# A change to a kernel

A Trainium2 kernel in raw Bass. Each change is traced through the code before it is run; then its result is given, and at the end why.

## The inputs

From the reference program:

~~~python
D_MODEL = 1024
BATCH = 1
SEQ = 512
DEPTH = 1
DEC_BATCH = 8
DEC_SEQ = 1
PAST_LEN = 2048
PAGE_SIZE = 128
N_META = 16
GLA_HEADS = 4
GLA_DK = 64
GLA_DV = 128
GLA_LOWRANK = 16
GLA_GATE_TAU = 16.0
GLA_CHUNK = 64
SWA_HEADS = 8
SWA_KV_HEADS = 2
SWA_HEAD_DIM = 64
SWA_GROUP = SWA_HEADS // SWA_KV_HEADS
WINDOW = 128
SWA_BLOCK = 128
NUM_BUCKETS = 32
MAX_DISTANCE = 128
N_EXPERTS = 32
TOP_K = 4
D_FF = 1024
SWIGLU_ALPHA = 1.702
SWIGLU_LIMIT = 7.0
MOE_BLOCK = 128
RMS_EPS = 1e-6
GLA_QK = GLA_HEADS * GLA_DK
GLA_V = GLA_HEADS * GLA_DV
SWA_Q = SWA_HEADS * SWA_HEAD_DIM
SWA_KV = SWA_KV_HEADS * SWA_HEAD_DIM
MIX_WIDTH = GLA_V + SWA_Q
IN_SIZES = (GLA_QK, GLA_QK, GLA_V, GLA_V, GLA_LOWRANK, SWA_Q, SWA_KV, SWA_KV)
D_IN = GLA_QK * 2 + GLA_V * 2 + GLA_LOWRANK + SWA_Q + SWA_KV * 2
kernel_name = "hymba_gla_swa_sink_moe_step"
_drawn_inputs = setup_inputs
def setup_inputs(seed: int = 0) -> dict:
    key = jax.random.key(seed)
    ks = iter(jax.random.split(key, 32))
    f32 = jnp.float32
    def nrm(shape, scale=1.0):
        return jax.random.normal(next(ks), shape, f32) * scale
    def gain(shape):
        return 1.0 + nrm(shape, 0.1)
    return {
        "x_prompt": nrm((BATCH, SEQ, D_MODEL)),
        "x_sample": nrm((DEC_BATCH, DEC_SEQ, D_MODEL)),
        "state_gla": nrm((DEPTH, DEC_BATCH, GLA_HEADS, GLA_DK, GLA_DV)),
        "cache_swa_k": nrm((DEPTH, DEC_BATCH, WINDOW, SWA_KV_HEADS, SWA_HEAD_DIM)),
        "cache_swa_v": nrm((DEPTH, DEC_BATCH, WINDOW, SWA_KV_HEADS, SWA_HEAD_DIM)),
        "meta_tokens": nrm((N_META, D_MODEL)),
        "rel_bias_table": nrm((NUM_BUCKETS, SWA_HEADS), 0.5),
        "g_mix": gain((DEPTH, D_MODEL)),
        "w_in": nrm((DEPTH, D_MODEL, D_IN), D_MODEL ** -0.5),
        "w_a_up": nrm((DEPTH, GLA_LOWRANK, GLA_QK), GLA_LOWRANK ** -0.5),
        "b_a": nrm((DEPTH, GLA_QK), 0.1),
        "g_gla_out": gain((DEPTH, GLA_DV)),
        "g_swa_out": gain((DEPTH, SWA_Q)),
        "attn_sinks": nrm((DEPTH, SWA_HEADS), 0.5),
        "w_out": nrm((DEPTH, MIX_WIDTH, D_MODEL), MIX_WIDTH ** -0.5),
        "g_ffn": gain((DEPTH, D_MODEL)),
        "w_router": nrm((DEPTH, D_MODEL, N_EXPERTS), D_MODEL ** -0.5),
        "b_router": nrm((DEPTH, N_EXPERTS), 0.01),
        "w_up": nrm((DEPTH, N_EXPERTS, D_MODEL, 2 * D_FF), D_MODEL ** -0.5),
        "b_up": nrm((DEPTH, N_EXPERTS, 2 * D_FF), 0.01),
        "w_down": nrm((DEPTH, N_EXPERTS, D_FF, D_MODEL), D_FF ** -0.5),
        "b_down": nrm((DEPTH, N_EXPERTS, D_MODEL), 0.01),
        "g_final": gain((D_MODEL,)),
    }
def setup_inputs(seed=0):
    import zlib
    import numpy as np
    out = dict(_drawn_inputs(seed))
    spreads = {}
    factors = {'attn_sinks': 8.0, 'b_up': 8.0, 'b_down': 8.0}
    for name, (base, spread) in spreads.items():
        noise = np.random.default_rng([zlib.crc32(name.encode()), seed]).standard_normal(out[name].shape)
        drawn = base * np.exp(spread * noise) if base else spread * noise
        out[name] = jnp.asarray(drawn.astype(out[name].dtype))
    for name, factor in factors.items():
        out[name] = (out[name] * factor).astype(out[name].dtype)
    return out
~~~

## The kernel

This version passes the check below. Parts that the changes do not touch are left out, as marked.

~~~python
import math
from contextlib import ExitStack
import concourse.bass as bass
from concourse import mybir
F32 = mybir.dt.float32
F32R = mybir.dt.float32r
BF16 = mybir.dt.bfloat16
I32 = mybir.dt.int32
U32 = mybir.dt.uint32
ALU = mybir.AluOpType
ACT = mybir.ActivationFunctionType
AX = mybir.AxisListType.X
# ... lines 13 to 15 left out
SEQ, META, NS = 512, 16, 8
SMALL = META + NS
PT = SEQ // P
NTILE = PT + 1
T = SMALL + SEQ
HALF = T // 2
TOK = SEQ + NS
GH, DK, DV, LOWRANK, CHUNK = 4, 64, 128, 16, 64
QH, KVH, HD, WIN = 8, 2, 64, 128
# ... lines 25 to 43 left out
HF = D // 2
# ... lines 45 to 47 left out
def moe_layer(nc, x_prompt, x_sample, state_gla, cache_k, cache_v, meta, bias_tab, g_mix, w_in, w_a_up, b_a,
# ... lines 49 to 55 left out
    rows = [SMALL] + [P] * PT
    cols = [(0, SMALL)] + [(SMALL + P * i, SMALL + P * (i + 1)) for i in range(PT)]
    with ExitStack() as ctx:
# ... lines 59 to 110 left out
        y_last = R("y_last", [P, HF])
        g_final_bc = R("g_final_bc", [P, D])
        t_sq = R("t_sq", [P, D])
        t_diag = R("t_diag", [P, NTILE, 2, P])
# ... lines 115 to 121 left out
        t_hitT = R("t_hitT", [P, NTILE, P])
        T_UNITS = [None, (0, 1), (5, 6), (9, 10), (2, 11)]
        assert all(u in SLOT[:UPU] for pair in T_UNITS[1:] for u in pair)
        def slot_pair(t, i):
            return t_small[:, 2 * i:2 * i + 2, :] if t == 0 else raw[:, T_UNITS[t][i], :].rearrange("p (k n) -> p k n", k=2)
# ... lines 127 to 169 left out
        before = R("before", [P, P], BF16)
# ... lines 171 to 236 left out
        ps = ctx.enter_context(nc.psum_tensor("ps", [P, 8, 512], F32))
# ... lines 238 to 269 left out
        hits_made, hitT_psum, hitT_copied = parts_made, vec_psum, vec_ready
# ... lines 271 to 275 left out
        xT_ready, x0_psum = sem("xT_ready"), sem("x0_psum")
# ... lines 277 to 281 left out
        t_loaded, t_diags, t_pairs = [sem(f"t_loaded{t}") for t in range(NTILE)], sem("t_diags"), sem("t_pairs")
        t_rest_loaded, T_REST = ld_x, [48] + [32] * PT
        ld_gfinal, t_summed, t_root, t_y, t_stored = sem("ld_gfinal"), sem("t_summed"), sem("t_root"), sem("t_y"), sem("t_stored")
# ... lines 285 to 294 left out
        NROWP = 2 + 3 * PT
# ... lines 296 to 312 left out
        def pair_bank(t):
            return (0, 4, 6, 2, 0)[t]
# ... lines 315 to 331 left out
        def _(pool):
# ... lines 333 to 391 left out
            pool.sem_inc(y_free, 1)
# ... lines 393 to 395 left out
            def gather(b):
# ... lines 397 to 404 left out
                pool.sem_inc(rows_asked, 1)
# ... lines 406 to 408 left out
            def scatter(b, out_idx, y_rows):
                pool.wait_ge(y_ready, b + 2)
                pool.wait_ge(out_idx_ready, b + 1)
                pool.sem_inc(rows_asked, 1)
# ... lines 413 to 424 left out
            with pool.Fori(2, nb) as b:
                gather(b + 2)
                pool.wait_ge(scattered, 16 * b - 16)
                pool.sem_inc(y_free, 1)
# ... lines 429 to 431 left out
        def _(sp):
            def load_up(e, j, cond):
# ... lines 434 to 436 left out
                else:
                    sp.sem_inc(weights_asked, 1)
                    sp.dma_start(raw[:, SLOT[j], :], src, cond=cond).then_inc(landed[j], 16)
            def load_down(e, j, cond):
# ... lines 441 to 443 left out
                else:
                    sp.sem_inc(weights_asked, 1)
# ... lines 446 to 448 left out
            for i in range(PT):
# ... lines 450 to 494 left out
            for t in range(NTILE):
                n, lo = (NS, META) if t == 0 else (P, 0)
                first = SEQ if t == 0 else P * (t - 1)
                if t == PT:
                    sp.wait_ge(mixT_psum, 2)
                    sp.wait_ge(outputs, 4 * 16)
                    load_up(0, 0, None)
                    load_up(0, 1, None)
                    sp.wait_ge(max_ready, PT)
                    load_up(0, 2, None)
                    sp.wait_ge(pv_psum, PT)
                    load_up(0, 3, None)
                    sp.wait_ge(mixT_psum, 2 * NTILE)
                    load_up(0, 4, None)
                    sp.wait_ge(out_psum, NTILE)
                    for j in range(5, UPU):
                        load_up(0, j, None)
                sp.wait_ge(h2_ready, t + 1)
                sp.dma_start(xn_dram[first:first + n, :], h2[lo:lo + n, :]).then_inc(h2_stored, 16)
                if t < PT:
                    sp.dma_start(xr[:], x_prompt[0, P * t:P * t + P, :]).then_inc(ld_xr, 16)
            load_down(0, 0, None)
            load_down(0, 1, None)
            sp.wait_ge(h2_stored, 16 * NTILE)
            sp.wait_ge(caches_stored, 2 * 16)
            sp.wait_ge(lg_psum, NTILE)
            load_down(0, 2, None)
            load_down(0, 3, None)
            sp.wait_ge(table_made, 1)
            nb = block_count(sp)
            e_up, new_up = expert(sp, 1), is_new(sp, 1)
            for j in range(UPU):
                sp.wait_ge(up_used, j + 1)
                load_up(e_up, j, new_up)
            sp.dma_start(g_final_bc[:], g_final.rearrange("(a n) -> a n", a=1).to_broadcast([P, D])).then_inc(ld_gfinal, 16)
            with sp.Fori(2, nb) as b:
                e_up, new_up = expert(sp, b), is_new(sp, b)
                e_dn, new_dn = expert(sp, b - 1), is_new(sp, b - 1)
                for j in range(UPU):
                    sp.wait_ge(up_used, UPU * b + (j + 1 - UPU))
                    load_up(e_up, j, new_up)
                for j in range(DNU):
                    sp.wait_ge(dn_used, DNU * b + (j + 1))
                    load_down(e_dn, j, new_dn)
            e_dn, new_dn = expert(sp, nb - 1), is_new(sp, nb - 1)
            for j in range(DNU):
                sp.wait_ge(dn_used, DNU * nb + (j + 1))
                load_down(e_dn, j, new_dn)
            parts = [(NS, META, SEQ)] + [(P, 0, P * i) for i in range(PT)]
            scattered_rows = scattered_blocks(sp)
# ... lines 545 to 552 stand in the diff
                sp.dma_start(dst, t_x2[t][first_row:first_row + n, :]).then_inc(t_stored, 16)
            sp.wait_ge(t_stored, 16 * NTILE)
        @block.scalar
        def _(act):
            own = Own(act, act_own)
            with nc.allow_non_contiguous_dma(reason="columns of small tables"):
                act.dma_start(tab_sb[:], bias_tab).then_inc(ld_tables, 16)
                act.dma_start(hot_sb[:], bucket_hot).then_inc(ld_tables, 16)
                act.dma_start(vec_rows[0:KT, :], g_mix[0].rearrange("(k p) -> k p", p=P)).then_inc(ld_gmix, 16)
                act.dma_start(vec_rows[KT:KT + GH, :], g_gla[0:1, :].to_broadcast([GH, P])).then_inc(ld_gmix, 16)
                act.dma_start(vec_rows[KT + GH:2 * KT, :], g_swa[0].rearrange("(k p) -> k p", p=P)).then_inc(ld_gmix, 16)
                act.dma_start(vec_rows[2 * KT:NVEC, :], b_a[0].rearrange("(k p) -> k p", p=P)).then_inc(ld_gmix, 16)
            for t in range(NTILE):
                r = rows[t]
                act.wait_ge(x_var, t + 1)
                act.activation(stat[0:r, 5 + t:6 + t], stat[0:r, t:t + 1], ACT.Sqrt).then_inc(x_root, 1)
                act.wait_ge(x_rstd, t + 1)
                act.activation(x_sb[0:r, t, :], x_sb[0:r, t, :], ACT.Copy, scale=stat[0:r, 10 + t:11 + t]).then_inc(hn_ready, 1)
            act.wait_ge(skew_psum, 1)
            for i in range(2):
                own.step(act.activation(skew_src[:, 4 * i:4 * i + 4, P:2 * P], ps[:, i, :].rearrange("p (h x) -> p h x", h=4), ACT.Copy))
            own.step(act.activation(bias_s[:], ps[0:QH, 2, 0:WIN], ACT.Copy))
            own.settle()
            act.sem_inc(skew_filled, 1)
            act.wait_ge(w_a_cleared, 1)
            with nc.allow_non_contiguous_dma(reason="columns of small tables"):
                for i in range(4):
                    act.dma_start(w_a_sb[32 * i:32 * i + LOWRANK, :], w_a_up[0]).then_inc(ld_small, 16)
                act.dma_start(b_row[:], b_router[0:1, :]).then_inc(ld_small, 16)
                act.dma_start(sink_col[:], sinks[0].rearrange("(p a) -> p a", a=1)).then_inc(ld_small, 16)
                act.dma_start(sink_bc[:], sinks[0:1, :].to_broadcast([P, QH])).then_inc(ld_small, 16)
            act.wait_ge(flanks, 2)
            act.dma_start(skew_dram, skew_src[:, :, :]).then_inc(skew_written, 16)
            act.wait_ge(vec_ready, 1)
            def copy_colp(n):
                name = COLP[n // 2][0]
                half = slice(HALF * (n % 2), HALF * (n % 2) + HALF)
                src = ps[:, n % 4, 0:HALF]
                act.wait_ge(colp_psum, n + 1)
                if name[:2] == "sq":
                    for i in range(2):
                        g, j = divmod(2 * int(name[2]) + i, 4)
                        ins = act.activation(sqT[HD * g:HD * g + HD, j, half], ps[HD * i:HD * i + HD, n % 4, 0:HALF],
                                             ACT.Copy, scale=SQRT_HD)
                    ins.then_inc(colp_copied, 1)
                    return
                dst, func, kw = {
                    "ga": (gaT[:, half], ACT.Copy, {}), "gk": (gkT[:, int(name[-1]) if name[-1] in "01" else 0, half], ACT.Copy, {}),
                    "gq": (gqT[:, int(name[-1]) if name[-1] in "01" else 0, half], ACT.Copy, {"scale": DK ** -0.5}),
                    "z0": (zT[:, 0, half], ACT.Identity, {"bias": b_aT[:, 0:1]}),
                    "z1": (zT[:, 1, half], ACT.Identity, {"bias": b_aT[:, 1:2]}),
                    "sk": (skT[:, half], ACT.Copy, {}),
# ... lines 605 to 625 left out
            for i in range(2):
                half = slice(GH * DV // 2 * i, GH * DV // 2 * (i + 1))
                own.step(act.activation(gv[0:SMALL, 0, half], ps[QUAD[i], 4, 0:256], ACT.Copy))
                own.step(act.activation(gate[0:SMALL, 0, half], ps[QUAD[2 + i], 4, 0:256], ACT.Copy))
            own.step(act.activation(sv[0:SMALL, 0, :], ps[0:SMALL, 5, 0:P], ACT.Copy))
            for i in range(2):
                half = slice(GH * DV // 2 * i, GH * DV // 2 * (i + 1))
                own.step(act.activation(sig_small[:, half], ps[QUAD[2 + i], 4, 0:256], ACT.Sigmoid))
            own.settle()
            act.sem_inc(gv_copied, 1)
            act.sem_inc(sig_made, 1)
            act.sem_inc(sv_copied, 1)
# ... lines 638 to 677 left out
                r = rows[t]
                if t == 0:
                    act.wait_ge(out_psum, 1)
                    for i in range(4):
                        act.activation(h2[0:SMALL, 256 * i:256 * i + 256], ps[QUAD[i], 6, 0:256], ACT.Copy).then_inc(small_out, 1)
                act.wait_ge(x2_var, t + 1)
                act.activation(norm[0:r, 25:26], norm[0:r, 24:25], ACT.Sqrt).then_inc(x2_root, 1)
            def finish(t):
                r = rows[t]
                for hf in range(2):
                    act.wait_ge(h2T_psum, 2 * t + hf + 1)
                    act.activation(mixT[:, 4 * hf:4 * hf + 4, 0:r],
                                   ps[:, 4 + hf, :].rearrange("p (k q) -> p k q", k=4)[:, :, 0:r], ACT.Copy).then_inc(h2T_ready, 1)
                act.wait_ge(top_ready, t + 1)
                act.activation(norm[0:r, 32:36], top_v[0:r, 0:TOPK], ACT.Exp, bias=norm[0:r, 40:41],
                               accum_out=norm[0:r, 41:42]).then_inc(gate_exp, 1)
            for t in range(NTILE):
                if t < PT:
                    softmax(t + 1)
                x2_rms(t)
                if t == 0:
                    act.wait_ge(consts, NCONST + 1)
                    act.dma_start(slot_dram.rearrange("s (h x) -> (s h) x", h=4).rearrange("(p k) x -> p k x", p=P),
                                  bc(zeros[:], 1, [P, 4 * TOK * TOPK // P, 2 * P])).then_inc(slots_cleared, 16)
                if t < PT:
                    move_pT(t + 1)
                    roots(t + 1)
                finish(t)
            act.drain().then_inc(mixer_left, 1)
            def hold(b):
                act.wait_ge(gathered, 16 * b + 16)
                act.wait_ge(xT_ready, 16 * b)
                act.activation(x_hold[:], x_rows[:], ACT.Copy).then_inc(x_held, 1)
            def sigmoid(b):
                act.wait_ge(g_ready, b + 1)
                act.activation(act_s[:], act_g[:], ACT.Sigmoid, scale=ALPHA).then_inc(sigm_ready, 1)
            def y_out(b):
                act.wait_ge(dn_used, DNU * b + 3 * DNU)
                act.wait_ge(y_free, b + 1)
                act.activation(y_rows[:], ps[:, 2, :], ACT.Copy).then_inc(y_ready, 1)
            act.sem_inc(y_ready, 1)
            act.wait_ge(x0_psum, 1)
            for h in range(2):
                act.activation(xT[SUB * h:SUB * h + SUB], ps[0:SUB, 3:5, :].rearrange("p a (c h s) -> p h (a c) s", c=4, h=2)[:, h],
                               ACT.Copy).then_inc(xT_ready, 8)
            hold(1)
            sigmoid(0)
            hold(2)
            act.wait_ge(table_made, 1)
# ... lines 727 to 734 stand in the diff
            act.wait_ge(hitT_psum, 2)
            act.activation(t_hitT[:, 0:4, :], ps[:, 3, :].rearrange("p (t q) -> p t q", t=4), ACT.Copy).then_inc(hitT_copied, 1)
            act.activation(t_hitT[:, 4, :], ps[:, 4, 0:P], ACT.Copy).then_inc(hitT_copied, 1)
            act.wait_ge(dn_used, DNU * nb + 2 * DNU)
            act.activation(y_last[:], ps[:, 2, :], ACT.Copy).then_inc(hitT_copied, 1)
            for t in range(NTILE):
                r = rows[t]
                act.wait_ge(t_summed, t + 1)
                own.do(act.activation(t_sq[0:r, :], t_x2[t][0:r, :], ACT.Square, accum_out=t_stat[0:r, t, 0:1]))
                act.activation(t_stat[0:r, t, 1:2], t_stat[0:r, t, 0:1], ACT.Sqrt, scale=1.0 / D, bias=t_eps[0:r, :]).then_inc(t_root, 1)
        @block.vector
        def _(dve):
            own = Own(dve, dve_own)
            step, settle, do = own.step, own.settle, own.do
            junk = v_gate[:, NTILE - 1].rearrange("p a n -> p (a n)")
            def x_variance(t):
                r = rows[t]
                dve.wait_ge(ld_x[t], 32 if t == 0 else 16)
                do(dve.tensor_tensor_reduce(junk[0:r, :], x_sb[0:r, t, :], x_sb[0:r, t, :], 1.0, 0.0, ALU.mult, ALU.add,
                                            stat[0:r, t:t + 1]))
                do(dve.tensor_scalar(stat[0:r, t:t + 1], stat[0:r, t:t + 1], 1.0 / D, EPS, ALU.mult, ALU.add))
                dve.sem_inc(x_var, 1)
            def x_inverse(t):
                r = rows[t]
                dve.wait_ge(x_root, t + 1)
                dve.reciprocal(stat[0:r, 10 + t:11 + t], stat[0:r, 5 + t:6 + t]).then_inc(x_rstd, 1)
            def take_hT(t):
                a, z = cols[t]
                for hf in range(2):
                    dve.wait_ge(hT_psum, 2 * t + hf + 1)
                    dve.tensor_tensor(hT[:, 4 * hf:4 * hf + 4, a:z],
                                      ps[:, 4 + (2 * t + hf) % 4, :].rearrange("p (k q) -> p k q", k=4)[:, :, 0:z - a],
                                      bc(g_mixT[:, 4 * hf:4 * hf + 4], 2, [P, 4, z - a]), ALU.mult).then_inc(hT_ready, 1)
            x_variance(0)
            x_variance(1)
            x_inverse(0)
            x_variance(2)
            x_inverse(1)
            dve.wait_ge(vec_psum, 1)
            do(dve.tensor_copy(vecT[:], ps[:, 3, 0:NVEC]))
            dve.sem_inc(vec_ready, 1)
            x_variance(3)
            x_inverse(2)
            take_hT(0)
            x_variance(4)
            x_inverse(3)
            take_hT(1)
            x_inverse(4)
            for t in range(2, NTILE):
# ... lines 784 to 807 left out
            dve.sem_inc(decay_ready, 1)
# ... lines 809 to 813 left out
            dve.sem_inc(gla_ready, 1)
# ... lines 815 to 827 left out
            dve.sem_inc(rowsT_copied, 1)
# ... lines 829 to 837 left out
            for g in range(KVH):
                half = slice(HD * g, HD * g + HD)
                step(dve.tensor_copy(q_swa[half, :, 4 * g:4 * g + 4],
                                     sqT[half, :, META:SMALL].rearrange("p j b -> p b j")))
            settle()
            dve.sem_inc(diags_made, 1)
            def take_states(p):
                dve.wait_ge(kv_psum, p + 1)
                for c in ((0,) if p == 0 else (2 * p - 1, 2 * p)):
# ... lines 847 to 855 left out
                    dve.sem_inc(state_made, 1)
            take_states(0)
            dve.wait_ge(ld_sample, LOADED_SAMPLE)
            for b in range(NS):
# ... lines 860 to 865 left out
                dve.sem_inc(s_state_made, 1)
# ... lines 867 to 875 left out
            dve.sem_inc(s_shifted, 1)
# ... lines 877 to 897 left out
            def scores(t):
# ... lines 899 to 914 left out
                dve.sem_inc(max_ready, 1)
            def take_attention(t):
# ... lines 917 to 926 left out
                dve.sem_inc(pv_copied, 1)
# ... lines 928 to 934 left out
            def variances(t):
# ... lines 936 to 943 left out
                dve.sem_inc(m_var, 1)
            def make_mix(t):
# ... lines 946 to 955 left out
                dve.sem_inc(mix_ready, 1)
# ... lines 957 to 965 left out
            def residual(t):
# ... lines 967 to 979 left out
                dve.sem_inc(x2_var, 1)
# ... lines 981 to 986 left out
            def choose(t):
# ... lines 988 to 994 left out
                dve.sem_inc(top_ready, 1)
            def route(t):
# ... lines 997 to 1012 left out
                dve.sem_inc(routed, 1)
# ... lines 1014 to 1032 left out
            for t in range(NTILE):
                residual(t)
                if t < PT:
# ... lines 1036 to 1041 left out
                if t < PT:
# ... lines 1043 to 1104 left out
            dve.sem_inc(order_made, 1)
# ... lines 1106 to 1121 left out
            dve.sem_inc(over_made, 1)
            dve.wait_ge(over_psum, 1)
            step(dve.tensor_copy(blk_expert[:], ps[:, 1, 0:BLKS]))
            step(dve.tensor_copy(blk_start[:], ps[:, 1, 2 * BLKS:3 * BLKS]))
            step(dve.tensor_copy(blk_row[0:1, 0:2 * BLKS], ps[0:1, 1, 0:2 * BLKS]))
            step(dve.tensor_copy(blk_row[0:1, 2 * BLKS:2 * BLKS + 1], blk_cols[0:1, 3:4]))
            step(dve.tensor_scalar(blk_row[0:1, 2 * BLKS + 1:2 * BLKS + 2], blk_cols[0:1, 3:4], -1.0, None, ALU.add))
            settle()
            dve.sem_inc(table_made, 1)
            dve.sem_inc(mixer_left, 1)
            dve.wait_ge(mixer_left, 4)
            dve.wait_ge(slots_cleared, CLEARED)
            def pick_outputs(b):
                dve.wait_ge(y_free, b + 1)
                dve.tensor_copy(out_idx[:], out_idx_all[:, column(b)]).then_inc(out_idx_ready, 1)
            def select(dst, b, s):
                dve.tensor_tensor(dst[:], expert_of_row[:].to_broadcast([P, SUB]), blk_expert[:, column(b)].to_broadcast([P, SUB]),
                                  ALU.is_equal).then_inc(s, 1)
            def clamp(b):
                dve.wait_ge(up_used, UPU * b + UPU)
                dve.tensor_scalar(act_g[:], ps[:, 0, :], LIMIT, None, ALU.min).then_inc(g_ready, 1)
                dve.tensor_scalar(act_l[:], ps[:, 1, :], LIMIT, -LIMIT, ALU.min, ALU.max).then_inc(up_read, 1)
            def swiglu(o, b):
                dve.wait_ge(up_read, b + 1)
                o.do(dve.scalar_tensor_tensor(act_l[:], act_l[:], 1.0, act_g[:], ALU.add, ALU.mult))
                dve.wait_ge(sigm_ready, b + 1)
                dve.tensor_tensor(act_g[:], act_l[:], act_s[:], ALU.mult).then_inc(a_ready, 1)
            def turn(dst_at, src_at, done):
                for side in range(2):
                    for group in range(2):
                        rows_in = slice(SUB * side + 32 * group, SUB * side + 32 * group + 32)
                        for parity in range(2):
                            rows_out = slice(SUB * side + 32 * parity, SUB * side + 32 * parity + 32)
                            dve.transpose(dst_at(rows_out, group), src_at(rows_in, parity)).then_inc(done, 1)
            def turn_x(b, part):
                early = 6
                first, last = ((0, early), (early, UPU))[part]
                dve.wait_ge(x_held, b)
                dve.wait_ge(up_used, UPU * b + (last - UPU))
                turn(lambda p, group: xT[p, first:last, 32 * group:32 * group + 32],
                     lambda p, parity: x_hold[p].rearrange("p (q r c) -> p q c r", q=2, c=UPU)[:, parity, first:last], xT_ready)
            def turn_a(b, dst):
                dve.wait_ge(a_ready, b + 1)
                turn(lambda p, group: dst[p, :, :, 32 * group:32 * group + 32],
                     lambda p, parity: act_g[p].rearrange("p (q r c t) -> p q c t r", q=2, c=DNU, t=2)[:, parity], aT_ready)
            find_slots(own, 1)
            indices(own, 1)
            find_slots(own, 2)
            indices(own, 2)
            dve.wait_ge(up_bias_done, 1)
            select(sel_up, 1, sel_up_ready)
            select(sel_dn, 0, sel_dn_ready)
# ... lines 1174 to 1186 stand in the diff
                dve.wait_ge(up_bias_done, b + 1)
                select(sel_up, b + 1, sel_up_ready)
                find_slots(o, b + 3)
# ... lines 1190 to 1196 stand in the diff
                select(sel_dn, b, sel_dn_ready)
# ... lines 1198 to 1203 stand in the diff
            step(dve.tensor_tensor(t_rank[:], bc(slots_row[:, 0:2 * TOPK:2], 1, [P, NTILE, TOPK]),
                                   slot_rank[:, :, column(e)].to_broadcast([P, NTILE, TOPK]), ALU.is_equal))
            settle()
            step(dve.tensor_tensor(t_hit[:], slots_row[:, 0:SUB].unsqueeze(1).unsqueeze(1).to_broadcast([P, NTILE, 2, SUB]),
                                   t_shift[:].unsqueeze(2).unsqueeze(2).to_broadcast([P, NTILE, 2, SUB]), ALU.is_equal))
            do(dve.tensor_tensor(t_rank[:], t_rank[:], gates[:], ALU.mult))
            do(dve.tensor_reduce(t_gate[:], t_rank[:], AX, ALU.add))
            dve.tensor_tensor(t_hit[:], t_hit[:], t_gate[:].unsqueeze(2).unsqueeze(2).to_broadcast([P, NTILE, 2, SUB]),
                              ALU.mult).then_inc(hits_made, 1)
            do(dve.memset(t_eps[:], EPS))
            def last_norm(t):
                r = rows[t]
                dve.wait_ge(t_root, t + 1)
                do(dve.reciprocal(t_stat[0:r, t, 2:3], t_stat[0:r, t, 1:2]))
                dve.wait_ge(ld_gfinal, 16)
                dve.scalar_tensor_tensor(t_x2[t][0:r, :], t_x2[t][0:r, :], t_stat[0:r, t, 2:3], g_final_bc[0:r, :], ALU.mult,
                                         ALU.mult).then_inc(t_y, 1)
            def weigh_slots(t):
                r = rows[t]
                x2 = t_x2[t]
                dve.wait_ge(t_loaded[t], 16)
                if t == 0:
                    dve.wait_ge(t_cleared, 1)
                    dve.wait_ge(t_rest_loaded[0], T_REST[0])
                for k in range(TOPK if t == 0 else 2):
                    do(dve.scalar_tensor_tensor(x2[0:r, :], slot_pair(t, k // 2)[0:r, k % 2, :], gates[0:r, t, k:k + 1], x2[0:r, :],
                                                ALU.mult, ALU.add))
            def add_products(t):
                r = rows[t]
                dve.wait_ge(t_pairs, t + 1)
                do(dve.tensor_tensor(t_x2[t][0:r, :], ps[0:r, pair_bank(t):pair_bank(t) + 2, :].rearrange("p a n -> p (a n)"),
                                     t_x2[t][0:r, :], ALU.add))
                dve.sem_inc(t_summed, 1)
            weigh_slots(0)
            weigh_slots(1)
            weigh_slots(2)
            add_products(0)
# ... lines 1241 to 1250 stand in the diff
            last_norm(4)
        @block.tensor
        def _(pe):
            mm = nc.tensor.matmul
            pe.wait_ge(ld_tables, 32)
            for h in range(QH):
                mm(ps[:, h // 4, P * (h % 4):P * (h % 4) + P], tab_sb[:, h:h + 1].to_broadcast([BUCKETS, P]), hot_sb[:],
                   start=True, stop=True)
            mm(ps[0:QH, 2, 0:WIN], tab_sb[:], hot_sb[:], start=True, stop=True).then_inc(skew_psum, 1)
            pe.wait_ge(consts, 1)
            pe.wait_ge(ld_gmix, 64)
            pe.transpose(ps[:, 3, 0:NVEC], vec_rows[:], ident[0:NVEC, 0:NVEC]).then_inc(vec_psum, 1)
            for t in range(NTILE):
                r = rows[t]
                pe.wait_ge(hn_ready, t + 1)
                for hf in range(2):
                    n = 2 * t + hf
                    if n >= 4:
                        pe.wait_ge(hT_ready, n - 3)
                    for k in range(4):
                        ins = pe.transpose(ps[:, 4 + n % 4, P * k:P * k + r], x_sb[0:r, t, P * (4 * hf + k):P * (4 * hf + k + 1)],
                                           ident[0:r, 0:r])
                    ins.then_inc(hT_psum, 1)
            pe.wait_ge(skew_filled, 1)
            pe.wait_ge(vec_ready, 1)
            def column_product(n):
                name, w, c0 = COLP[n // 2]
                half = slice(HALF * (n % 2), HALF * (n % 2) + HALF)
                pe.wait_ge(hT_ready, 6 if n == 0 else 2 * NTILE)
                if n >= 4:
                    pe.wait_ge(colp_copied, n - 3)
                if name[0] == "z":
                    pe.wait_ge(ld_small, LOADED_SMALL)
                    return mm(ps[:, n % 4, 0:HALF], w_a_sb[:, c0:c0 + P], gaT[:, half], start=True, stop=True)
                if name == "ga":
                    for k in range(KT):
                        part = slice(32 * (k % 4), 32 * (k % 4) + 32)
                        ins = mm(ps[part, n % 4, 0:HALF], w[:, k, 0:32], hT[:, k, half], start=(k < 4), stop=(k >= 4))
                    return ins
                for k in range(KT):
                    ins = mm(ps[:, n % 4, 0:HALF], w[:, k, c0:c0 + P], hT[:, k, half], start=(k == 0), stop=(k == KT - 1))
                return ins
            pe.wait_ge(ld_win[0], 16)
            for n in range(NCOLP):
                if n == 16:
                    pe.wait_ge(ld_win[1], 16)
                column_product(n).then_inc(colp_psum, 1)
            pe.wait_ge(ld_win[2], 16)
            for k in range(KT):
                for i in range(4):
                    ins = mm(ps[32 * i:32 * i + 32, 4, 0:256], hT[:, k, 0:32], w_c_cols[:, k, 256 * i:256 * i + 256],
# ... lines 1302 to 1304 left out
            for k in range(KT):
                ins = mm(ps[0:SMALL, 5, 0:P], hT[:, k, 0:SMALL], w_d_cols[:, k, :], start=(k == 0), stop=(k == KT - 1))
            ins.then_inc(rowp_psum, 1)
            def row_product(t, w, c0, n, bank):
                a, z = cols[t]
                for k in range(KT):
                    ins = mm(ps[:, bank, 0:n], hT[:, k, a:z], w[:, k, c0:c0 + n], start=(k == 0), stop=(k == KT - 1))
# ... lines 1312 to 1323 left out
            def state_products(p):
                if p:
                    pe.wait_ge(state_made, 2 * p - 1)
                    pe.wait_ge(gv_copied, p + 1)
                    pe.wait_ge(sv_copied, min(p + 1, PT))
                for c in ((0,) if p == 0 else (2 * p - 1, 2 * p)):
                    t, r0, n = (0, 0, META) if c == 0 else (p, CHUNK * ((c - 1) % 2), CHUNK)
                    for h in range(GH):
                        part, pair = head(h)
                        ins = mm(ps[part, state_bank(c), DV * pair:DV * pair + DV], ks_rows[r0:r0 + n, t, pair, part],
# ... lines 1334 to 1343 left out
            for i in range(PT):
# ... lines 1345 to 1352 left out
            for b in range(NS):
                for h in range(GH):
                    part, pair = head(h)
                    at = 256 * (b % 2) + DV * pair
                    ins = mm(ps[part, b // 2, at:at + DV], k_diag[:, b, DK * h:DK * h + DK], gv[0:SMALL, 0, DV * h:DV * h + DV],
# ... lines 1358 to 1371 left out
            for b in range(NS):
                ins = mm(ps[0:QH, 2 + b // 4, P * (b % 4):P * (b % 4) + P], q_swa[:, b, :], kT_s[:, b, :], start=True, stop=True)
# ... lines 1374 to 1376 left out
            for h in range(GH):
                part, pair = head(h)
                for b in range(NS):
                    ins = mm(ps[0:SMALL, h % 2, 256 + DV * pair:256 + DV * pair + DV], q_diag[part, pair, b, :], states[part, b, pair, :],
# ... lines 1381 to 1389 left out
            for b in range(NS):
                ins = mm(ps[0:QH, 2 + b // 4, P * (b % 4):P * (b % 4) + P], pT_s[:, b, :], v_s[:, b, :], start=True, stop=True)
# ... lines 1392 to 1401 left out
            def score(t):
# ... lines 1403 to 1409 left out
                for h in (0, 4, 1, 5, 2, 6, 3, 7):
                    g = h // 4
                    half = slice(HD * g, HD * g + HD)
                    q = sqT[half, h % 4, a:z]
                    dst = ps[:, h // 2, 256 * (h % 2):256 * (h % 2) + 256]
                    if t == 1:
                        mm(dst[:, P - META:P], q, skT[half, 0:META], start=True, stop=True)
                        ins = mm(dst[:, P:2 * P], q, skT[half, a:z], start=True, stop=True)
                    else:
                        ins = mm(dst, q, skT[half, a - P:z], start=True, stop=True)
                ins.then_inc(score_psum, 1)
            def gla_weights(t):
                pe.wait_ge(max_ready, t)
                a, z = cols[t]
                for h in range(GH):
                    part, pair = head(h)
                    ins = mm(ps[:, 2 + h % 2, P * pair:P * pair + P], kd[part, pair, a:z], qd[part, pair, a:z], start=True, stop=True)
                ins.then_inc(a_psum, 1)
            def gla(t):
                a, z = cols[t]
                pe.wait_ge(a_masked, 2 * t)
                for h in range(GH):
                    part, pair = head(h)
                    o_at = slice(256 + DV * pair, 256 + DV * pair + DV)
                    mm(ps[:, 2 + h % 2, o_at], a_gla[:, h, :], gv[:, t, DV * h:DV * h + DV], start=True, stop=False,
                       skip_group_check=True)
                    for c in range(2):
                        ins = mm(ps[CHUNK * c:CHUNK * c + CHUNK, 2 + h % 2, o_at],
# ... lines 1438 to 1440 left out
            def attend(t):
# ... lines 1442 to 1450 left out
                def weigh(g):
                    pe.wait_ge(pT_copied, 4 * (t - 1) + 2 * g + 2)
                    n = META if t == 1 else P
                    for i in range(4):
                        dst = ps[:, g, P * i:P * i + P]
                        mm(dst, pT[0:n, 2 * g, i, :], sv[0:n, t - 1, :], start=True, stop=False)
                        ins = mm(dst, pT[:, 2 * g + 1, i, :], sv[:, t, :], start=False, stop=True)
# ... lines 1458 to 1463 left out
            def mix_out(t):
# ... lines 1465 to 1476 left out
                if t == 0:
                    pe.wait_ge(ld_wout, 16)
                    pe.wait_ge(sv_copied, NTILE)
                    for k in range(KT):
                        pe.wait_ge(mixT_ready, k // 4 + 1)
                        for i in range(4):
                            ins = mm(ps[32 * i:32 * i + SMALL, 6, 0:256], mixT[:, k, 0:r], w_out_sb[:, k, 256 * i:256 * i + 256],
# ... lines 1484 to 1488 left out
                for k in range(KT):
                    if k == 5 and t < PT:
                        gla_weights(t + 1)
                    pe.wait_ge(mixT_ready, 2 * t + k // 4 + 1)
                    for n in range(2):
                        ins = mm(ps[0:r, 6 + n, :], mixT[:, k, 0:r], w_out_sb[:, k, 512 * n:512 * n + 512], start=(k == 0),
# ... lines 1495 to 1504 left out
            def router(t):
                r = rows[t]
                mm(ps[0:r, 7, 0:NE], ones_f[0:1, 0:r], b_row[:], start=True, stop=False)
                for k in range(KT):
                    pe.wait_ge(h2T_ready, 2 * t + k // 4 + 1)
                    ins = mm(ps[0:r, 7, 0:NE], mixT[:, k, 0:r], w_router_sb[:, k, :], start=False, stop=(k == KT - 1))
                ins.then_inc(lg_psum, 1)
            score(1)
            for t in range(NTILE):
                mix_out(t)
                if t < PT:
# ... lines 1516 to 1521 left out
            def find(b):
                pe.wait_ge(hit_ready, b + 1)
                for t in range(NTILE):
                    ins = mm(ps[:, 5, 0:8], hit[:, t].rearrange("p u s -> p (u s)"), slot_cols[:, t, :], start=(t == 0),
# ... lines 1526 to 1528 left out
            for t in range(NTILE + 1):
                dst = ps[:, 0, NE * t:NE * t + NE]
                for i in range(t):
                    ins = mm(dst, ones_b[:], m_keep[:, i, :], start=(i == 0), stop=(i == NTILE - 1))
                if t < NTILE:
                    ins = mm(dst, before[:], m_keep[:, t, :], start=(t == 0), stop=True)
# ... lines 1535 to 1537 left out
            mm(ps[:, 2, 0:NE], ones_f[0:NE, :], blocks_ahead[:], start=True, stop=True).then_inc(order_psum, 1)
            pe.wait_ge(over_made, 1)
            ins = mm(ps[:, 1, 0:3 * BLKS], ones_f[:], blk_diag[:].rearrange("p a b -> p (a b)"), start=True, stop=True)
# ... lines 1541 to 1547 left out
            def bias(bank, c0, sel):
                for i in range(2):
                    ins = mm(ps[SUB * i:SUB * i + SUB, bank, :], sel[:], bias_parts[:, c0 + HF * i:c0 + HF * i + HF], start=True,
                             stop=False)
                return ins
            def up(b):
                pe.wait_ge(sel_up_ready, b + 1)
                if not (isinstance(b, int) and b == 0):
                    pe.wait_ge(up_read, b)
                bias(0, 0, sel_up)
                bias(1, FF, sel_up).then_inc(up_bias_done, 1)
                pe.wait_ge(xT_ready, 16 * b + 16)
                for j in range(UPU):
                    pe.wait_ge(landed[j], 16 * b + 16)
                    for bank in range(2):
                        for i in range(2):
                            c = FF * bank + HF * i
                            ins = mm(ps[SUB * i:SUB * i + SUB, bank, :], xT[:, j, :],
                                     raw[:, SLOT[j], c:c + HF], start=False, stop=(j == UPU - 1))
                    ins.then_inc(up_used, 1)
                    if isinstance(b, int):
                        if j in (1, 5):
                            find(b + 1 + j // 5)
                    elif j == 3:
                        find(b + 2)
            def down(b, aT, turn_hits=None):
                pe.wait_ge(sel_dn_ready, b + 1)
                pe.wait_ge(y_ready, b + 1)
                bias(2, 2 * FF, sel_dn).then_inc(dn_bias_done, 1)
                pe.wait_ge(aT_ready, 8 * b + 8)
                for j in range(DNU):
                    pe.wait_ge(landed[UPU + j], 16 * b + 16)
                    for r in range(2):
                        for i in range(2):
                            ins = mm(ps[SUB * i:SUB * i + SUB, 2, :], aT[:, j, r, :],
                                     raw[:, SLOT[UPU + j], D * r + HF * i:D * r + HF * i + HF], start=False,
                                     stop=(j == DNU - 1 and r == 1))
                    ins.then_inc(dn_used, 1)
                    if turn_hits and j == 2:
                        turn_hits()
            def turn_hits():
                pe.wait_ge(hits_made, 2)
                for t in range(NTILE):
                    r = rows[t]
                    ins = pe.transpose(ps[:, 3 + t // 4, P * (t % 4):P * (t % 4) + r], t_hit[0:r, t].rearrange("p a s -> p (a s)"),
                                       ident[0:r, 0:r])
                ins.then_inc(hitT_psum, 1)
            pe.sem_inc(dn_used, 2 * DNU)
            up(0)
            pe.wait_ge(table_made, 1)
            nb = block_count(pe)
            with pe.Fori(1, nb) as b:
                up(b)
                down(b - 1, aT)
            down(nb - 1, aT_last, turn_hits)
# ... lines 1603 to 1629 stand in the diff
_OUTS = [(1, SEQ, D), (NS, 1, D), (1, 1, GH, DK, DV), (1, 1, WIN, KVH, HD), (1, 1, WIN, KVH, HD), (1, NS, GH, DK, DV),
         (1, NS, WIN, KVH, HD), (1, NS, WIN, KVH, HD)]
def _bucket(dist):
    exact = BUCKETS // 2
    if dist < exact:
        return dist
    return min(exact + int(math.log(dist / exact) / math.log(WIN / exact) * (BUCKETS - exact)), BUCKETS - 1)
def kernel(**inputs):
    import numpy as _np
    import concourse.bacc as _bacc
    from concourse import mybir as _mybir
    from concourse.bass_utils import run_bass_kernel_spmd as _run
    nc = _bacc.Bacc("TRN2", target_bir_lowering=False, num_devices=1)
    arrays, args = {}, []
    for name in _INS:
        a = _np.ascontiguousarray(inputs[name])
        arrays[f"in_{name}_dram"] = a
        args.append(nc.dram_tensor(f"in_{name}_dram", a.shape, _mybir.dt.from_np(a.dtype), kind="ExternalInput").ap())
    hot = _np.zeros((BUCKETS, WIN), _np.float32)
    for x in range(WIN):
        hot[_bucket(WIN - 1 - x), x] = 1.0
    arrays["in_bucket_dram"] = hot
    args.append(nc.dram_tensor("in_bucket_dram", hot.shape, F32, kind="ExternalInput").ap())
    for i, shape in enumerate(_OUTS):
        args.append(nc.dram_tensor(f"out_{i}_dram", shape, F32, kind="ExternalOutput").ap())
    moe_layer(nc, *args)
    r = _run(nc, [arrays], core_ids=[0])
    return tuple(r.results[0][f"out_{i}_dram"] for i in range(len(_OUTS)))
~~~

## The check

Each version is built for the chip and then run in the instruction-level simulator with its race detector on. The run must end, and the outputs must be finite and agree with the reference within bounds. A version can fail by a data race, a semaphore race, a deadlock, NaN or inf, wrong values, a read of memory that it has not written, or a refusal by the build. The simulator fills memory that was never written with NaN and refuses most reads of bytes that still belong to an earlier tile. The race detector takes semaphore waits and drains, with what follows from them, as order. Queue order serves between TensorE's matmuls and transposes, except in the row-tile case below; on another engine it does not order a compute instruction's write after an earlier compute instruction's read, whatever the distance. It also counts as data races, when nothing orders them, two engines on one PSUM bank and 32-partition quadrant, reads included; two matmuls from different row tiles of one tiling mode into one bank and quadrant; and two Pool instructions in which different Q7 cores both read or both write the same 16 partitions, the cores being counted from each operand's start partition. A wait on an engine's compute instruction covers its earlier compute instructions. Most reads of SBUF or PSUM bytes last written under another tensor's name are refused, padding included.

## Change 1, to the kernel above

~~~diff
--- before.py
+++ after.py
@@ -545,8 +545,11 @@
             sp.wait_ge(scattered, 16 * scattered_rows)
             for t, (n, first_row, token) in enumerate(parts):
                 slots = slot_dram[TOPK * token:TOPK * (token + n), :].rearrange("(p k) n -> p k n", k=TOPK)
-                sp.dma_start(slot_pair(t, 0)[first_row:first_row + n], slots[:, 0:2, :]).then_inc(t_loaded[t], 16)
+                if t < PT:
+                    sp.dma_start(slot_pair(t, 0)[first_row:first_row + n], slots[:, 0:2, :]).then_inc(t_loaded[t], 16)
                 sp.dma_start(slot_pair(t, 1)[first_row:first_row + n], slots[:, 2:4, :]).then_inc(t_rest_loaded[t], 16)
+                if t == PT:
+                    sp.dma_start(slot_pair(t, 0)[first_row:first_row + n], slots[:, 0:2, :]).then_inc(t_loaded[t], 16)
             for t, (n, first_row, token) in enumerate(parts):
                 dst = y_s.rearrange("b s d -> (b s) d") if t == 0 else y_p[0, token:token + n, :]
                 sp.wait_ge(t_y, t + 1)
@@ -727,8 +730,8 @@
             nb = block_count(act)
             with act.Fori(1, nb) as b:
                 sigmoid(b)
+                y_out(b - 1)
                 hold(b + 2)
-                y_out(b - 1)
             for t in range(1, NTILE):
                 for k in range(2):
                     act.activation(t_diag[:, t, k, :], ident[:], ACT.Copy, scale=gates[:, t, 2 + k:3 + k]).then_inc(t_diags, 1)
@@ -1174,13 +1177,13 @@
             find_slots(own, 3)
             turn_x(1, 0)
             clamp(0)
-            turn_x(1, 1)
             swiglu(own, 0)
             before_loop = own.n
             nb = block_count(dve)
             with dve.Fori(1, nb) as b:
                 STEPS = 5
                 o = Own(dve, dve_own, b * STEPS + (before_loop - STEPS))
+                turn_x(b, 1)
                 dve.wait_ge(dn_used, DNU * b + DNU)
                 turn_a(b - 1, aT)
                 indices(o, b + 2)
@@ -1190,7 +1193,6 @@
                 turn_x(b + 1, 0)
                 dve.wait_ge(aT_ready, 8 * b)
                 clamp(b)
-                turn_x(b + 1, 1)
                 swiglu(o, b)
                 pick_outputs(b - 1)
                 dve.wait_ge(dn_bias_done, b)
@@ -1198,6 +1200,7 @@
                 assert o.n == STEPS, o.n
             own = Own(dve, dve_own, nb * STEPS + (before_loop - STEPS))
             step, do, settle = own.step, own.do, own.settle
+            dve.sem_inc(xT_ready, 8)
             turn_a(nb - 1, aT_last)
             e = expert(dve, nb - 1)
             step(dve.tensor_scalar(t_shift[:].unsqueeze(2), pos_table[:, :, column(e)], blk_start[:, column(nb - 1)], None, ALU.subtract))
@@ -1241,10 +1244,10 @@
             weigh_slots(3)
             add_products(1)
             last_norm(0)
-            weigh_slots(4)
             add_products(2)
             last_norm(1)
             add_products(3)
+            weigh_slots(4)
             last_norm(2)
             add_products(4)
             last_norm(3)
@@ -1603,27 +1606,28 @@
             def rest_slots(t):
                 r = rows[t]
                 pe.wait_ge(t_rest_loaded[t], T_REST[t])
-                if t == 4:
-                    pe.wait_ge(t_summed, 1)
                 for n in range(2):
                     for k in range(2):
-                        mm(ps[0:r, pair_bank(t) + n, :], t_diag[0:r, t, k, 0:r], slot_pair(t, 1)[0:r, k, 512 * n:512 * n + 512],
-                           start=(k == 0), stop=False)
+                        ins = mm(ps[0:r, pair_bank(t) + n, :], t_diag[0:r, t, k, 0:r], slot_pair(t, 1)[0:r, k, 512 * n:512 * n + 512],
+                                 start=False, stop=(k == 1))
+                ins.then_inc(t_pairs, 1)
             def last_rows(t):
                 r = rows[t]
                 for n in range(2):
                     half = slice(SUB * n, SUB * n + SUB)
-                    ins = mm(ps[0:r, pair_bank(t) + n, :], t_hitT[half, t, 0:r], y_last[half, :], start=(t == 0), stop=True)
-                ins.then_inc(t_pairs, 1)
+                    ins = mm(ps[0:r, pair_bank(t) + n, :], t_hitT[half, t, 0:r], y_last[half, :], start=True, stop=(t == 0))
+                if t == 0:
+                    ins.then_inc(t_pairs, 1)
             pe.wait_ge(hitT_copied, 3)
             pe.wait_ge(t_diags, 2 * PT)
+            pe.wait_ge(hitT_copied, 4)
+            for t in range(PT):
+                last_rows(t)
             rest_slots(1)
-            pe.wait_ge(hitT_copied, 4)
-            last_rows(0)
-            last_rows(1)
+            pe.wait_ge(t_summed, 1)
+            last_rows(4)
             for t in range(2, NTILE):
                 rest_slots(t)
-                last_rows(t)
 _INS = ["x_prompt", "x_sample", "state_gla", "cache_swa_k", "cache_swa_v", "meta_tokens", "rel_bias_table", "g_mix",
         "w_in", "w_a_up", "b_a", "g_gla_out", "g_swa_out", "attn_sinks", "w_out", "g_ffn", "w_router", "b_router",
         "w_up", "b_up", "w_down", "b_down", "g_final"]
~~~

### Trace

1. The diff, hunk by hunk.
 - SP tail: for t = 4, `slot_pair(4, 0)` (unit 2, `t_loaded[4]`) is asked for after `slot_pair(4, 1)` (unit 11, `t_rest_loaded[4]`).
 - ACT loop: `y_out(b - 1)` now stands before `hold(b + 2)`.
 - DVE prologue: `turn_x(1, 1)` leaves; the loop begins with `turn_x(b, 1)`.
 - DVE loop: `turn_x(b + 1, 1)` leaves its place between `clamp(b)` and `swiglu(o, b)`.
 - DVE after the loop: `dve.sem_inc(xT_ready, 8)`.
 - DVE tail: `weigh_slots(4)` moves behind `add_products(3)`.
 - PE tail: `last_rows` opens the accumulation with `start=True`, `rest_slots` closes it; `t_pairs` is raised by `last_rows(0)`, then by `rest_slots(1..4)`; banks 0 to 7.

2. SP hunk. The same two copies reach the same units and semaphores. No wait stands between them, so only the issue order changes. `weigh_slots(4)` waits on `t_loaded[4]`, and PE waits on `t_rest_loaded[4]` at 32 separately. Each semaphore keeps its own count, so neither wait can be met by the other copy.

3. Counts of `xT_ready`. `turn` raises its semaphore 2·2·2 = 8 times. Block 0 gives 2·8 = 16 from ACT. `turn_x(1, 0)` makes 24, and `turn_x(1, 1)` at the top of b = 1 makes 32. In trip b, part 1 of block b brings 16b + 16, then part 0 of block b + 1 brings 16b + 24. After b = nb - 1 the total is 16nb + 8; the new `sem_inc` makes 16nb + 16. The last `hold` is `hold(nb + 1)`, waiting for 16(nb + 1) = 16nb + 16. The count is exact; with an empty loop it would be 32, what `hold(2)` wants.

4. Can the plain increment by 8 meet a wait in place of transposes? The final wait needs every increment, so `x_hold` is rewritten only after `turn_x(nb, 0)` has completed. PE's last wait, 16nb in `up(nb - 1)`, precedes any later increment: `turn_x(nb, 0)` first waits `up_used` for 6 units of that `up`. ACT's `hold(nb)` also waits 16nb, and `turn_x(nb, 0)` waits `x_held` at nb, which that hold raises. No semaphore race here.

5. Prologue deadlock? ACT runs `hold(1)`, `sigmoid(0)`, `hold(2)`. `hold(2)` needs 32, hence DVE's trip 1. DVE reaches it after `swiglu(own, 0)`, which needs `sigm_ready` 1 from `sigmoid(0)`, issued before `hold(2)`. `turn_x(1, 1)` needs `x_held` 1 and `up_used` at UPU, both supplied by `hold(1)` and `up(0)`. `table_made` is raised earlier by DVE itself. It goes through.

6. A middle trip, b = 5. DVE first runs `turn_x(5, 1)`: `x_held` 5 from ACT's trip 3, `up_used` 5·UPU after `up(4)`. PE's `up(5)` then sees 96. `turn_x(6, 0)` needs `x_held` 6 from `hold(6)` in ACT's trip 4. That hold waits for 96, just made, and now also stands behind `y_out(3)`.
 `y_out(3)` needs `dn_used` 6·DNU; with the initial 2·DNU that is the end of `down(3)`, which PE issues before `up(5)`. `down(3)` needs `aT_ready` 32 from DVE's trip 4, `y_ready` 4 from `y_out(2)`, and `sel_dn` chosen in trip 3. None depends on `hold(6)`.

7. Does `y_free` close a loop? `y_out(4)` in ACT's trip 5 needs `y_free` 5. Pool's printed loop issues `gather(b + 2)`, waits `scattered` at 16b - 16, then raises `y_free`. The inside of `gather`, Pool's prologue and the loop's tail are left out. By the buffer's use, a gather of block 7 into `x_rows` needs `hold(6)`, in ACT's trip 4, and so does not need the displaced `hold(7)`. The scatter of block 3 follows `y_out(3)`, also trip 4. Nothing printed requires `hold(b + 2)` before `y_out(b - 1)`.

8. Last trip. ACT does `sigmoid(nb - 1)`, `y_out(nb - 2)`, then `hold(nb + 1)`, which sleeps until DVE leaves its loop. After `clamp(nb - 1)`, DVE needs from the other engines only that sigmoid, `y_free` and `dn_bias_done` from `down(nb - 2)`. Those come without the hold, after which `sem_inc` releases ACT before DVE turns to its tail. The hold comes before the `t_diag` copies, and nothing in DVE up to the `sem_inc` needs those.

9. Memory around the moved turn. It writes `xT[:, 6:]`; `up(b - 1)` has read it by `up_used` UPU·b. `x_hold` stays stable, since `hold(b + 1)` wants 16(b + 1). Removing the turn after `clamp` takes away waits on `x_held` and `up_used`; `clamp` has the latter, and `swiglu` keeps its own `dve.wait_ge(up_read, b + 1)`, covering the reads of `act_l` and `act_g`. The turns do not touch `o.n`, so `STEPS` of 5 still holds. `y_rows` remains guarded by `y_free`.

10. PE accumulation flags. `last_rows(t)` for n = 0, 1 writes all 512 columns of bank `pair_bank(t) + n` with `start=True`. The Trainium skill's PSUM page says such a matmul clears the bits of its bank and quadrants and sets those of its output, and later matmuls without the flag add. `rest_slots(t)` then adds k = 0, 1 to the same 128 rows. Tile 0 has a single matmul per bank, stopped at once. The sum has the same three terms as before.

11. Banks. Pairs are 0-1, 4-5, 6-7, 2-3, and 0-1 again. `last_rows(3)` writes banks 2 and 3, `last_rows(1)` bank 4: are ACT's reads over? PE waits `hitT_copied` 3 (one from `vec_ready`, two copies) and 4 (`y_last` from bank 2) before any of them. Banks 0 and 1 were read by `clamp(nb - 1)`, earlier on DVE than the instruction raising `hits_made` to 2, which PE awaited in `turn_hits`. Banks 6 and 7 date from the mixer, left before `sel_up`.
 Reuse of 0-1 by `last_rows(4)` follows `pe.wait_ge(t_summed, 1)`, raised after `add_products(0)` settles.

12. Row tiles. The two matmuls of `last_rows` use partitions 0-63 and 64-127 but different banks; t = 0 and t = 4 put the same half into the same bank. A half-row matmul followed by a full-row one in one bank is not two row tiles of one mode. PE starts and completes matmuls in program order by the TensorE page, and `router` has the same kind of sequence, K = 1 and then K = 128. No collision is found.

13. Counts in the tail. `last_rows(0)` gives `t_pairs` 1, `rest_slots(1)` gives 2, then 3, 4, 5, each on the last matmul of its bank pair. `add_products(t)` waits t + 1. PE stops for `t_summed` 1 with `t_pairs` at 2; DVE needs `weigh_slots(0..2)`, which depend on loads, then pair 1. It proceeds. `weigh_slots(4)` precedes `add_products(4)`, and each of its steps settles through `do`.

14. Weighing. The riskiest access is ACT's final overwrite of `x_hold`, closed by `dve.sem_inc(xT_ready, 8)` together with the eight transposes. Next is PE's reuse of banks 0 and 1, closed by `t_summed`. Pool's hidden waits leave a small risk of a deadlock. The forecast is a pass.

Verdict before the run: it passes the check (chance of passing: 87 in 100).

### Result

The version passed the check. It also gave the right result on a Trainium2 chip.

## Why change 1 passed

A near version deadlocked:

~~~text
DeadlockException: Deadlock detected!
simulate(): machine quiescent with 10 timeline(s) still parked — deadlock:
  The program has branches, so an instruction said to be still to come may never run.
  Core 0: ACT is stuck at I-1278 (Activation, kernel.py:713): xT_ready (Sem225) is 744 and must be >= 752. Everything found on this core that adds to it has run; ACT I-1242 (Activation, kernel.py:724) is the last in program order.
  Core 0: PE is stuck at I-3920 (Matmult, kernel.py:1552): y_ready (Sem236) is 45 and must be >= 46. ACT I-1287 (Activation, kernel.py:720) adds 1 on each pass of its loop, and ACT is stuck in that loop at I-1278.
[cut]
~~~

From that version to this one:

~~~diff
--- before.py
+++ after.py
@@ -731,6 +731,6 @@
             with act.Fori(1, nb) as b:
                 sigmoid(b)
+                y_out(b - 1)
                 hold(b + 2)
-                y_out(b - 1)
             for t in range(1, NTILE):
                 for k in range(2):
@@ -1201,4 +1201,5 @@
             own = Own(dve, dve_own, nb * STEPS + (before_loop - STEPS))
             step, do, settle = own.step, own.do, own.settle
+            dve.sem_inc(xT_ready, 8)
             turn_a(nb - 1, aT_last)
             e = expert(dve, nb - 1)
~~~

The easiest place to break it was the last ACT pass. `hold(b + 2)` then becomes `hold(nb + 1)`, which executes `act.wait_ge(xT_ready, 16 * b)` for 16nb + 16. In the kernel before the change, `turn_x(1, 1)` before the loop and two turns per pass brought the count to exactly that. With `turn_x(b, 1)` at the head of each pass, the second half of block nb is never turned, so the total stops at 16nb + 8. The added `dve.sem_inc(xT_ready, 8)` supplies the rest.

The near version's message shows the shortage: `xT_ready` is 744 and 752 is wanted. That is 16·46 + 8 against 16·47, so nb is 46, and the message says that every adder found has run. `hold(47)` therefore never ends. With the old order, `y_out(44)` stood behind it: `y_ready` held 1 + 44 = 45, and `down(45)` wanted 46.

Putting `y_out(b - 1)` first lets that output leave, but it adds nothing to `xT_ready`. By the code, the new order alone would still hang, and the increment alone likely suffices; neither was run. The deciding rule, from code and message, is that a wait needs increments amounting to its threshold.

The trace in hindsight. Step 3 decided it, with 16nb + 8 before the increment and 16nb + 16 after; nb = 46 gives the message's 744 and 752. Step 8 rightly lets the final hold sleep until DVE leaves its loop. Step 7 rested on left-out lines of `gather` and Pool's code and inferred the gather's dependence on `hold(6)` from buffer use. The pass settles that doubt for the simulated run, and the right result on the chip shows no hang in that run. Step 14 names the increment as protection for overwriting `x_hold`; its part shown by the message is to let that wait end at all.

To carry over. When a producer call moves from the end of a loop pass to the head of the next, recount its semaphore after the last pass against the largest wait left, including waits of look-ahead blocks that are never used.
